# A change to a kernel

A Trainium2 kernel in Tile. Each change is traced through the code before it is run; then its result is given, and at the end why.

## The inputs

From the reference program:

~~~python
D_MODEL = 1024
BATCH = 1
SEQ = 512
DEPTH = 1
MOBA_HEADS = 8
MOBA_HEAD_DIM = 64
MOBA_BLOCK = 256
MOBA_TOPK = 3
MOBA_Q_CHUNK = 16
RET_HEADS = 8
RET_QK_DIM = 64
RET_V_DIM = 128
RET_CHUNK = 128
D_FF = 4 * D_MODEL
ROPE_THETA = 10000.0
EPS = 1e-6
MOBA_W = MOBA_HEADS * MOBA_HEAD_DIM
RET_QK_W = RET_HEADS * RET_QK_DIM
RET_V_W = RET_HEADS * RET_V_DIM
IN_SPLITS = (MOBA_W, MOBA_W, MOBA_W, RET_QK_W, RET_QK_W, RET_V_W, RET_V_W, D_MODEL, D_MODEL)
IN_WIDTH = 3 * MOBA_W + 2 * RET_QK_W + 2 * RET_V_W + 2 * D_MODEL
N_ADA = 6
kernel_name = "hybrid_moba_retention_adaln_block"
_drawn_inputs = setup_inputs
def setup_inputs(seed: int = 0) -> dict:
    key = jax.random.key(seed)
    ks = jax.random.split(key, 16)
    f32 = jnp.float32
    def nrm(k, shape, fan_in):
        return jax.random.normal(k, shape, f32) * (fan_in ** -0.5)
    return {
        "x": jax.random.normal(ks[0], (BATCH, SEQ, D_MODEL), f32),
        "c": jax.random.normal(ks[1], (BATCH, D_MODEL), f32),
        "ln1_w": 1.0 + 0.02 * jax.random.normal(ks[2], (DEPTH, D_MODEL), f32),
        "ln2_w": 1.0 + 0.02 * jax.random.normal(ks[3], (DEPTH, D_MODEL), f32),
        "w_ada": nrm(ks[4], (DEPTH, D_MODEL, N_ADA * D_MODEL), D_MODEL),
        "b_ada": 0.02 * jax.random.normal(ks[5], (DEPTH, N_ADA * D_MODEL), f32),
        "w_in": nrm(ks[6], (DEPTH, D_MODEL, IN_WIDTH), D_MODEL),
        "ret_gn_w": 1.0 + 0.02 * jax.random.normal(ks[7], (DEPTH, RET_V_W), f32),
        "w_moba_o": nrm(ks[8], (DEPTH, MOBA_W, D_MODEL), MOBA_W),
        "w_ret_o": nrm(ks[9], (DEPTH, RET_V_W, D_MODEL), RET_V_W),
        "w_out": nrm(ks[10], (DEPTH, D_MODEL, D_MODEL), D_MODEL),
        "w_ff1": nrm(ks[11], (DEPTH, D_MODEL, D_FF), D_MODEL),
        "w_ff2": nrm(ks[12], (DEPTH, D_FF, D_MODEL), D_FF),
        "final_norm_w": 1.0 + 0.02 * jax.random.normal(ks[13], (D_MODEL,), f32),
    }
def setup_inputs(seed=0):
    import zlib
    import numpy as np
    out = dict(_drawn_inputs(seed))
    spreads = {}
    factors = {'ln1_w': 5.173, 'ln2_w': 13.841, 'ret_gn_w': 21.781, 'final_norm_w': 7.516}
    for name, (base, spread) in spreads.items():
        noise = np.random.default_rng([zlib.crc32(name.encode()), seed]).standard_normal(out[name].shape)
        drawn = base * np.exp(spread * noise) if base else spread * noise
        out[name] = __import__('jax').numpy.asarray(drawn.astype(out[name].dtype))
    for name, factor in factors.items():
        out[name] = (out[name] * factor).astype(out[name].dtype)
    return out
~~~

## The kernel

This version passes the check below. Parts that the changes do not touch are left out, as marked.

~~~python
from collections import deque
from contextlib import ExitStack, nullcontext
import concourse.bass as bass
import concourse.tile as tile
from concourse import bass_utils, mybir
from concourse._compat import with_exitstack
F32 = mybir.dt.float32
F32R = mybir.dt.float32r
AF = mybir.ActivationFunctionType
ALU = mybir.AluOpType
AX = mybir.AxisListType
P = 128
D = 1024
S = 512
NT = S // P
NK = D // P
DFF = 4096
HD = 64
EPS = 1e-6
MQ, MK, MV, RQ, RK, RV, RG, GA, GR = 0, 512, 1024, 1536, 2048, 2560, 3584, 4608, 5632
@with_exitstack
def block_kernel(
# ... lines 23 to 29 left out
    b_ada: bass.AP,
    w_in: bass.AP,
    ret_gn_w: bass.AP,
    w_moba_o: bass.AP,
    w_ret_o: bass.AP,
    w_out: bass.AP,
    w_ff1: bass.AP,
    w_ff2: bass.AP,
    final_norm_w: bass.AP,
    k_rope: bass.AP,
    k_decay: bass.AP,
    k_cap: bass.AP,
    k_ident: bass.AP,
    out: bass.AP,
):
    nc = tc.nc
    w_ada, w_in, w_moba_o, w_ret_o, w_out, w_ff1, w_ff2 = (
        w[0] for w in (w_ada, w_in, w_moba_o, w_ret_o, w_out, w_ff1, w_ff2)
    )
    xs, outs = x[0], out[0]
    ACT, DVE, POOL, PE = nc.scalar, nc.vector, nc.gpsimd, nc.tensor
    dma = nc.sync.dma_start
    def pool(name, side="left"):
        stack = ExitStack()
        p = stack.enter_context(tc.tile_pool(name=name, bufs=1, side=side, reuse_waits="tile"))
        return stack, p
    psum = ctx.enter_context(tc.tile_pool(name="psum", bufs=1, space=bass.MemoryType.PSUM))
    def ps(tag):
        return psum.tile([P, 512], F32, name=f"ps_{tag}", tag=tag, bufs={"acc": 4, "S": 2, "PT": 1, "O": 1}[tag])
    g_stack, G = pool("G")
    ctx.enter_context(g_stack)
    h_stack, H = pool("H")
    hh = [H.tile([P, S], F32R, name=f"hh{j}", tag=f"hh{j}") for j in range(NK)]
    hl = [H.tile([P, S], F32R, name=f"hl{j}", tag=f"hl{j}") for j in range(NK)]
    z_stack, Z = pool("Z", "right")
    vm_stack, VM = pool("VM", "right")
    st_stack, ST = pool("start")
    ident = G.tile([P, P], F32, name="ident")
    dma(ident, k_ident)
    crow = ST.tile([8, P], F32, name="crow")
    dma(crow, c[0].rearrange("(a b) -> a b", b=P))
    params = ST.tile([72, P], F32, name="params")
    cap = G.tile([P, P], F32, name="cap")
    def load_params():
        for row, src in ((0, ln1_w), (8, ln2_w), (16, ret_gn_w), (24, b_ada)):
            n = src.shape[1] // P
            dma(params[row : row + n, :], src[0].rearrange("(a b) -> a b", b=P))
        dma(cap, k_cap)
    ones = G.tile([P, P], F32R, name="ones")
    ones32 = ST.tile([P, P], F32, name="ones32")
    POOL.memset(ones32, 1.0)
    DVE.tensor_copy(ones, ones32)
    mhalf = G.tile([P, 1], F32, name="mhalf")
    POOL.memset(mhalf, -0.5)
    epsc = G.tile([P, 1], F32, name="epsc")
    POOL.memset(epsc, EPS)
    c_ps = ps("O")
    PE.transpose(c_ps[:, :8], crow, ident[:8, :8])
    ccol = ST.tile([P, 8], F32, name="ccol")
    DVE.tensor_copy(ccol, c_ps[:, :8])
    csig = ST.tile([P, 8], F32, name="csig")
    ACT.activation(csig, ccol, AF.Sigmoid)
    cact = G.tile([P, 8], F32, name="cact")
    DVE.tensor_mul(cact, ccol, csig)
    cols = G.tile([P, 72], F32, name="cols")
    cols1 = G.tile([P, 72], F32, name="cols1")
    def param_columns():
        cols_ps = ps("O")
        PE.transpose(cols_ps[:, :72], params, ident[:72, :72])
        DVE.tensor_copy(cols, cols_ps[:, :72])
        DVE.tensor_scalar_add(cols1, cols, 1.0)
    def ln1c(j):
        return cols[:, j : j + 1]
    def ln2c(j):
        return cols[:, 8 + j : 9 + j]
    def gnc(j):
        return cols[:, 16 + j : 17 + j]
    def badac(i, j, plus1=False):
        return (cols1 if plus1 else cols)[:, 24 + 8 * i + j : 25 + 8 * i + j]
    pieces = [0]
    def load_raw(parts, width=1024):
        raw = G.tile([P, 1024], F32, name="raw", tag="raw", bufs=3)
        for view, src in parts:
            dma(view(raw), src)
        return raw
    def load_w(parts, width=1024, lo_engine=None, pool=G):
        raw = load_raw(parts)
        hi = pool.tile([P, 1024], F32R, name="whi", tag="whi", bufs=4 if pool is G else 2)
        lo = pool.tile([P, 1024], F32R, name="wlo", tag="wlo", bufs=4 if pool is G else 2)
        ACT.activation(hi[:, :width], raw[:, :width], AF.Copy)
        pieces[0] += 1
        eng = lo_engine or POOL
        eng.tensor_sub(lo[:, :width], raw[:, :width], hi[:, :width].bitcast(F32))
        return hi, lo
    def v3(t, n):
        return t.rearrange("p (k n) -> p k n", n=n)
    def rows(w, k0, nk, c0, n):
        return w[k0 * P : (k0 + nk) * P, c0 : c0 + n].rearrange("(k p) n -> p k n", p=P)
    def load_256(w, k0, c0):
        hi, lo = load_w([(lambda t: v3(t, 256), rows(w, k0, 4, c0, 256))])
        return v3(hi, 256), v3(lo, 256)
    def load_pair(w, k0, ca, cb):
        hi, lo = load_w(
            [
                (lambda t: v3(t, 256)[:, :, 0:P], rows(w, k0, 4, ca, P)),
                (lambda t: v3(t, 256)[:, :, P:256], rows(w, k0, 4, cb, P)),
            ]
        )
        return v3(hi, 256), v3(lo, 256)
    def load_512(w, k0, c0):
        hi, lo = load_w([(lambda t: v3(t, 512), rows(w, k0, 2, c0, 512))])
        return v3(hi, 512), v3(lo, 512)
    def mm3(o, lh, ll, rh, rl, first, last):
        PE.matmul(o, lh, rh, start=first, stop=False)
        PE.matmul(o, lh, rl, start=False, stop=False)
        PE.matmul(o, ll, rh, start=False, stop=last)
    def split(src, hi, lo, eh, el):
        if eh is ACT:
            ACT.activation(hi, src, AF.Copy)
        else:
            eh.tensor_copy(hi, src)
        return el.tensor_sub(lo, src, hi.bitcast(F32)).ins
    def token_rstd(work, ss, t, tag):
        r = work.tile([P, 2], F32, name="rstd", tag=tag, bufs=4)
        POOL.tensor_scalar(r[:, 0:1], ss, 1.0 / D, EPS, op0=ALU.mult, op1=ALU.add)
        POOL.tensor_tensor(r[:, 1:2], r[:, 0:1], mhalf, op=ALU.pow)
        return r[:, 1:2]
    def ada_cols(hi, lo, n0, dst):
        PE.matmul(dst, hi[:, n0 : n0 + P], ones[:, 0:2], start=True, stop=False)
        PE.matmul(dst, lo[:, n0 : n0 + P], ones[:, 0:2], start=False, stop=True)
    acc_mv = [ps("acc") for _ in range(NT)]
    acc_q0, acc_k0 = ps("S"), ps("S")
    wada_v = w_ada.rearrange("(k p) (i n) -> p k i n", p=P, n=D)
    def load_ada(j, parts=((0, 8),)):
        t = ST.tile([P, 8, 2, P], F32, name="wada", tag="wada", bufs=3)
        for k0, k1 in parts:
            for i in range(2):
                dma(t[:, k0:k1, i, :], wada_v[:, k0:k1, i, j * P : (j + 1) * P])
        return t
    xt = [ST.tile([P, D], F32, name=f"x{t}") for t in range(NT)]
    wada0 = load_ada(0)
    for t in range(NT):
        dma(xt[t], xs[t * P : (t + 1) * P, :])
        if t == 0:
            load_params()
    param_columns()
    for t in range(NT):
        sq = ST.tile([P, D], F32, name="sq", tag="sq", bufs=1)
        ss = ST.tile([P, 1], F32, name="ss", tag="ss", bufs=4)
# ... lines 179 to 181 left out
    def shift_scale(j, wa):
        acc = ST.tile([P, 256], F32, name="adaacc", tag="adaacc", bufs=2)
        wav = wa.rearrange("p k a n -> p k (a n)")
        DVE.tensor_scalar(acc, wav[:, 0, :], cact[:, 0:1], None, op0=ALU.mult)
        for k in range(1, 8):
            DVE.scalar_tensor_tensor(acc, wav[:, k, :], cact[:, k : k + 1], acc, op0=ALU.mult, op1=ALU.add)
        ahi = ST.tile([P, 256], F32R, name="adahi", tag="adahi", bufs=2)
        alo = ST.tile([P, 256], F32R, name="adalo", tag="adalo", bufs=2)
        split(acc, ahi, alo, ACT, DVE)
        cp = ps("O")
        ada_cols(ahi, alo, 0, cp[:, 0:2])
        ada_cols(ahi, alo, P, cp[:, 2:4])
        return cp
    def load_first(j):
        return load_w(
            [
                (lambda t: t[:, 0:512], w_in[j * P : (j + 1) * P, MV : MV + 512]),
                (lambda t: t[:, 512:640], w_in[j * P : (j + 1) * P, MQ : MQ + P]),
                (lambda t: t[:, 640:768], w_in[j * P : (j + 1) * P, MK : MK + P]),
            ],
            768,
            POOL,
        )
    def h_tile(j, cp):
        mod = ST.tile([P, 2], F32, name="mod", tag="mod", bufs=3)
        DVE.tensor_scalar(mod[:, 0:1], cp[:, 0:1], badac(0, j), None, op0=ALU.add)
        DVE.tensor_scalar(mod[:, 1:2], cp[:, 2:3], badac(1, j, True), ln1c(j), op0=ALU.add, op1=ALU.mult)
        tp = ps("PT")
        for t in range(NT):
            PE.transpose(tp[:, t * P : (t + 1) * P], xt[t][:, j * P : (j + 1) * P], ident)
        h32 = ST.tile([P, S], F32, name="h32", tag="h32", bufs=2)
        ACT.activation(h32, tp, AF.Identity, bias=mod[:, 0:1], scale=mod[:, 1:2])
        split(h32, hh[j], hl[j], ACT, DVE)
    w = load_first(0)
    ada = [wada0, load_ada(1)]
    cps = [shift_scale(0, ada[0])]
    ada.append(load_ada(2))
    cps.append(shift_scale(1, ada[1]))
    h_tile(0, cps[0])
    for j in range(NK):
        hi, lo = w
        if j + 3 < NK:
            ada.append(load_ada(j + 3))
        if j + 1 < NK:
            w = load_first(j + 1)
        if j + 2 < NK:
            cps.append(shift_scale(j + 2, ada[j + 2]))
        if j + 1 < NK:
            h_tile(j + 1, cps[j + 1])
        for t in range(NT):
            ts = slice(t * P, (t + 1) * P)
            mm3(acc_mv[t], hh[j][:, ts], hl[j][:, ts], hi[:, 0:512], lo[:, 0:512], j == 0, j == NK - 1)
        for a, c0 in ((acc_q0, 512), (acc_k0, 640)):
            mm3(a, hi[:, c0 : c0 + P], lo[:, c0 : c0 + P], hh[j], hl[j], j == 0, j == NK - 1)
    st_stack.close()
    a1_stack, A1 = pool("A1")
    def tmp32(name):
        tag, bufs = {
            "sw": ("rt", 2), "roped": ("rt", 2), "tmp": ("hd", 1), "osq": ("hd", 1), "sig": ("sig", 2),
        }.get(name, ("sig", 2))
        return A1.tile([P, S], F32, name=name, tag=tag, bufs=bufs)
    def proj_chunks(accs, ws, nk, bh, bl):
        for g, (hi, lo) in enumerate(ws):
            for i in range(2):
                if not accs[i:]:
                    accs.append(ps("acc"))
                cs = slice(i * P, (i + 1) * P)
                for k4 in range(4):
                    k = 4 * g + k4
                    mm3(accs[i], hi[:, k4, cs], lo[:, k4, cs], bh[k], bl[k], k == 0, k == nk - 1)
                yield
    def proj_256(w, c0, nk, bh, bl):
        accs = []
        for _ in proj_chunks(accs, [load_256(w, k0, c0) for k0 in range(0, nk, 4)], nk, bh, bl):
            pass
        return accs
    queue = deque()
    def fill(n):
        while n and queue:
            for task in list(queue)[:2]:
                if task not in primed:
                    primed.append(task)
                    next(task)
            if next(queue[0], "done") == "done":
                queue.popleft()
            else:
                n -= 1
    primed = []
    def project_256(w, c0, nk, bh, bl, end):
        ws = [load_256(w, k0, c0) for k0 in range(0, nk, 4)]
        yield
        accs, n = [], 0
        for _ in proj_chunks(accs, ws, nk, bh, bl):
            n += 1
            if n == nk // 2:
                end(accs)
            yield
    def project_pair(i):
        c0, c1 = (MQ, MK) if i < 4 else (RQ, RK)
        j = i % 4
        ws = [load_pair(w_in, k0, c0 + j * P, c1 + j * P) for k0 in (0, 4)]
        yield
        pair[i] = []
        yield from proj_chunks(pair[i], ws, NK, hh, hl)
    pair = {0: (acc_q0, acc_k0)}
    def rope(a, tab):
        sw, t = tmp32("sw"), tmp32("roped")
        for q0, q1 in ((0, 32), (32, 0), (64, 96), (96, 64)):
            ACT.activation(sw[q0 : q0 + 32, :], a[q1 : q1 + 32, :], AF.Copy)
        DVE.tensor_mul(t, a, tab[:, 0, :])
        POOL.tensor_mul(sw, sw, tab[:, 1, :])
        DVE.tensor_add(t, t, sw)
        return t
    def stack_q(t):
        q = A1.tile([P, 2, S], F32R, name="qs", tag="qs", bufs=2)
        for s in range(2):
            own, other = slice(64 * s, 64 * s + 64), slice(64 - 64 * s, 128 - 64 * s)
            DVE.tensor_copy(q[own, s, :], t[own, :])
            DVE.tensor_sub(q[other, s, :], t[own, :], q[own, s, :].bitcast(F32))
        return q
    def stack_k(t):
        kh = A1.tile([P, 2, S], F32R, name="kh", tag="kh", bufs=2)
        kl = A1.tile([P, S], F32R, name="kl", tag="kl", bufs=2)
        for s in range(2):
            own, other = slice(64 * s, 64 * s + 64), slice(64 - 64 * s, 128 - 64 * s)
            DVE.tensor_copy(kh[own, s, :], t[own, :])
            DVE.tensor_copy(kh[other, s, :], t[own, :])
            DVE.tensor_sub(kl[own, :], t[own, :], kh[own, s, :].bitcast(F32))
        return kh, kl
    def rope_table(i):
        tab = A1.tile([P, 2, S], F32, name="rope", tag="rope", bufs=1)
        dma(tab, k_rope[i].rearrange("a p s -> p a s"))
        return tab
    vm = []
    for t in range(NT):
        v = VM.tile([P, 8, P], F32R, name=f"vm{t}")
        src = acc_mv[t].rearrange("p (h d) -> p h d", d=HD)
        ACT.activation(v[:, :, 0:HD], src, AF.Copy)
        DVE.tensor_sub(v[:, :, HD:P], src, v[:, :, 0:HD].bitcast(F32))
        vm.append(v)
    ah, al = [None] * 4, [None] * 4
    qk = [None] * 8
    tabs = {}
    def rotate_q(i):
        qk[i] = [stack_q(rope(pair[i][0], tabs[i // 4]))]
    def rotate_k(i):
        qk[i] += stack_k(rope(pair[i][1], tabs[i // 4]))
        if i == 3:
            tabs[1] = rope_table(1)
    tabs[0] = rope_table(0)
    probs = [[None] * NT for _ in range(8)]
    def moba_scores(h, t):
        q, kh, kl = qk[h // 2]
        s, pb = h % 2, 64 * (h % 2)
        own = slice(pb, pb + 64)
        n = (t + 1) * P
        ts = slice(t * P, n)
        sc = ps("S")
        PE.matmul(sc[:, :n], q[:, s, ts], kh[:, s, :n], start=True, stop=False)
        PE.matmul(sc[:, :n], q[own, s, ts], kl[own, :n], start=False, stop=True)
        pr = A1.tile([P, S], F32, name="pr", tag="pr", bufs=4)
        st = A1.tile([P, 8], F32, name="stat", tag="stat", bufs=6)
        DVE.tensor_tensor(sc[:, ts], sc[:, ts], cap, op=ALU.min)
        if t >= 2:
            ACT.activation(pr[:, 0:256], sc[:, 0:256], AF.Copy, scale=1.0 / 256, accum_out=st[:, 0:1])
            DVE.tensor_scalar(st[:, 1:2], st[:, 0:1], 0.0, 0.0, op0=ALU.mult, op1=ALU.is_equal)
            DVE.tensor_scalar(st[:, 2:3], st[:, 1:2], -0.5, 2e38, op0=ALU.add, op1=ALU.mult)
            DVE.tensor_scalar(st[:, 3:4], st[:, 2:3], 3.4, None, op0=ALU.mult)
            DVE.tensor_scalar(sc[:, 0:256], sc[:, 0:256], st[:, 3:4], None, op0=ALU.min)
        DVE.tensor_reduce(st[:, 4:5], sc[:, :n], axis=AX.X, op=ALU.max)
        DVE.tensor_scalar(st[:, 5:6], st[:, 4:5], -0.125, None, op0=ALU.mult)
        ACT.activation(pr[:, :n], sc[:, :n], AF.Exp, bias=st[:, 5:6], scale=0.125, accum_out=st[:, 6:7])
        DVE.reciprocal(st[:, 7:8], st[:, 6:7])
        DVE.tensor_scalar(pr[:, :n], pr[:, :n], st[:, 7:8], None, op0=ALU.mult)
        probs[h][t] = pr
    def split_tiles(src, n, el):
        th = A1.tile([P, S], F32R, name="th", tag="th", bufs=2)
        tl = A1.tile([P, S], F32R, name="tl", tag="tl", bufs=2)
        last = split(src[:, :n], th[:, :n], tl[:, :n], ACT, el)
        return th, tl, last
    def moba_turn(h, kt):
        pt = ps("PT")
        for t in range(kt, NT):
            PE.transpose(pt[:, (t - kt) * P : (t - kt + 1) * P], probs[h][t][:, kt * P : (kt + 1) * P], ident)
        return split_tiles(pt, S - kt * P, DVE)
    attns = {}
    def moba_values(h, kt, o, th, tl):
        n = S - kt * P
        PE.matmul(o[:, kt * P :], vm[kt][:, h, :], th[:, :n], start=kt == 0, stop=False)
        PE.matmul(o[:, kt * P :], vm[kt][:, h, :], tl[:, :n], start=False, stop=kt == NT - 1)
        if kt < NT - 1:
            return
        p, s = divmod(h, 2)
        if s == 0:
            attns[p] = A1.tile([P, S], F32, name="attn", tag="attn_var", bufs=1)
        tmp = tmp32("tmp")
        ACT.activation(tmp[0:HD, :], o[64:128, :], AF.Copy)
        DVE.tensor_add(attns[p][64 * s : 64 * s + 64, :], o[0:64, :], tmp[0:HD, :])
        if s == 1:
            ah[p] = Z.tile([P, S], F32R, name=f"ah{p}", tag=f"a{p}")
            al[p] = Z.tile([P, S], F32R, name=f"al{p}", tag=f"a{p + 4}")
            split(attns[p], ah[p], al[p], DVE, POOL)
    vs = {}
    def ret_values(p):
        ws = [load_256(w_in, k0, RV + p * 256) for k0 in (0, 4)]
        yield
        vs[p] = []
        for t in range(NT):
            if t % 2 == 0:
                a = ps("acc")
            ts = slice(t * P, (t + 1) * P)
            for k in range(NK):
                hi, lo = (ws[k // 4][z][:, k % 4, :] for z in range(2))
                mm3(a[:, t % 2 * 256 : t % 2 * 256 + 256], hh[k][:, ts], hl[k][:, ts], hi, lo, k == 0, k == NK - 1)
            if t % 2:
                src = a.rearrange("p (t e) -> p t e", e=P)
                mu = A1.tile([P, 4], F32, name="mu", tag="mu", bufs=2)
                DVE.tensor_reduce(mu, src, axis=AX.X, op=ALU.add)
                DVE.tensor_scalar(mu, mu, -1.0 / P, None, op0=ALU.mult)
                v32 = tmp32("v32")
                v3d = v32.rearrange("p (t e) -> p t e", e=P)
                DVE.tensor_add(v3d, src, mu.rearrange("p (h o) -> p h o", o=1).to_broadcast([P, 4, P]))
                vh = Z.tile([P, S], F32R, name="vh", tag="v", bufs=8)
                vl = Z.tile([P, S], F32R, name="vl", tag="v", bufs=8)
                split(v32, vh, vl, ACT, POOL)
                vs[p].append((vh, vl))
            yield
    eh = A1.tile([P, 224], F32R, name="eh")
    es = A1.tile([P, 4], F32R, name="es")
    e32 = tmp32("e32")
    POOL.memset(e32, 0.0)
    POOL.memset(e32[:, 96:97], 1.0)
    for i in range(4):
        POOL.memset(e32[32 * i : 32 * i + 1, 256 + i : 257 + i], 1.0)
    DVE.tensor_copy(es, e32[:, 256:260])
    DVE.tensor_copy(eh, e32[:, 0:224])
    gate = [None] * 8
    def ret_gate(i2):
        def end(accs):
            for i, a in enumerate(accs):
                h = 2 * i2 + i
                gate[h] = Z.tile([P, S], F32, name=f"gate{h}", tag=f"z{h}")
                ACT.activation(gate[h], a, AF.Copy)
        return project_256(w_in, RG + i2 * 256, NK, hh, hl, end)
    def ret_silu(h):
        sig = tmp32("sig")
        ACT.activation(sig, gate[h], AF.Sigmoid)
        DVE.scalar_tensor_tensor(gate[h], gate[h], gnc(h), sig, op0=ALU.mult, op1=ALU.mult)
    def decay_table(h):
        dec = A1.tile([P, S], F32, name="dec", tag="dec", bufs=2)
        dma(dec, k_decay[h])
        return dec
    decs = {}
    def ret_scores(h, kt):
        q, kh, kl = qk[4 + h // 2]
        s, pb = h % 2, 64 * (h % 2)
        own = slice(pb, pb + 64)
        if kt == 0 and h < 7:
            decs[h + 1] = decay_table(h + 1)
        n = S - kt * P
        js = slice(kt * P, (kt + 1) * P)
        sc = ps("S")
        PE.matmul(sc[:, :n], kh[:, s, js], q[:, s, kt * P :], start=True, stop=False)
        PE.matmul(sc[:, :n], kl[own, js], q[own, s, kt * P :], start=False, stop=True)
        pr = A1.tile([P, S], F32, name="pr", tag="pr", bufs=4)
        DVE.tensor_mul(pr[:, :n], sc[:, :n], decs[h][:, :n])
        return split_tiles(pr, n, DVE)
    def ret_out(h, kt, o, th, tl):
        s, n = h % 2, S - kt * P
        vh, vl = (v[:, (kt % 2) * 256 + s * P : (kt % 2) * 256 + (s + 1) * P] for v in vs[h // 2][kt // 2])
        PE.matmul(o[:, kt * P :], vh, th[:, :n], start=kt == 0, stop=False)
        PE.matmul(o[:, kt * P :], vh, tl[:, :n], start=False, stop=False)
        PE.matmul(o[:, kt * P :], vl, th[:, :n], start=False, stop=kt == NT - 1)
        if kt < NT - 1:
            return None
        sq = tmp32("osq")
        ACT.activation(sq, o, AF.Square)
        DVE.tensor_mul(gate[h], gate[h], o)
        sh = A1.tile([P, S], F32R, name="sh", tag="pr", bufs=4)
        sl = A1.tile([P, S], F32R, name="sl", tag="pr", bufs=4)
        split(sq, sh, sl, ACT, DVE)
        return sh, sl
    def ret_variance(h, sh, sl):
        if h % 4 == 0:
            var[h // 4] = A1.tile([P, S], F32, name="var", tag="attn_var", bufs=1)
            POOL.memset(var[h // 4], 1.0)
        row = 32 * (h % 4)
        vp = ps("PT")
        pick = eh[:, 96 - row : 224 - row]
        PE.matmul(vp, pick, sh, start=True, stop=False)
        PE.matmul(vp, pick, sl, start=False, stop=True)
        ACT.activation(var[h // 4][row : row + 1, :], vp[row : row + 1, :], AF.Copy)
    var, rstd_rows = {}, {}
    zh, zl = [None] * 8, [None] * 8
    def ret_rstd(g):
        DVE.tensor_scalar(var[g], var[g], 1.0 / P, EPS, op0=ALU.mult, op1=ALU.add)
        ACT.activation(var[g], var[g], AF.Sqrt)
        DVE.reciprocal(var[g], var[g])
        rh = A1.tile([P, S], F32R, name="rh", tag="pr", bufs=4)
        rl = A1.tile([P, S], F32R, name="rl", tag="pr", bufs=4)
        split(var[g], rh, rl, ACT, DVE)
        rstd_rows[g] = rh, rl
    def ret_norm(h):
        rh, rl = rstd_rows[h // 4]
        pick = es[:, h % 4 : h % 4 + 1].to_broadcast([P, P])
        rp = ps("PT")
        PE.matmul(rp, pick, rh, start=True, stop=False)
        PE.matmul(rp, pick, rl, start=False, stop=True)
        zf = tmp32("zf")
        DVE.tensor_mul(zf, gate[h], rp)
        zh[h] = Z.tile([P, S], F32R, name=f"zh{h}", tag=f"z{h}")
        zl[h] = Z.tile([P, S], F32R, name=f"zl{h}", tag=f"a{h}")
        split(zf, zh[h], zl[h], ACT, POOL)
    mod2 = G.tile([P, 2, 8], F32, name="mod2")
    def ada_steps(work, which, eng, dst=None):
        todo = [(i, n0, k2) for i in which for n0 in range(0, D, 256) for k2 in range(4)]
        raws = []
        def load(step):
            i, n0, k2 = step
            raws.append(work.tile([P, 2, 256], F32, name="ada_raw", tag="ada_raw", bufs=2))
            dma(raws[-1], rows(w_ada, 2 * k2, 2, i * D + n0, 256))
        def finish(i, n0, hi, lo):
            cp = ps("acc")
            if dst is not None:
                PE.matmul(cp[:, 0:256], ones, hi, start=True, stop=False)
                PE.matmul(cp[:, 0:256], ones, lo, start=False, stop=True)
                DVE.tensor_add(dst[:, n0 : n0 + 256], dst[:, n0 : n0 + 256], cp[:, 0:256])
                return
            for n in range(2):
                ada_cols(hi, lo, n * P, cp[:, 2 * n : 2 * n + 2])
            for n in range(2):
                j = n0 // P + n
                col = cp[:, 2 * n : 2 * n + 1]
                if i == 3:
                    DVE.tensor_scalar(mod2[:, 0, j : j + 1], col, badac(3, j), None, op0=ALU.add)
                else:
                    DVE.tensor_scalar(mod2[:, 1, j : j + 1], col, badac(4, j, True), ln2c(j), op0=ALU.add, op1=ALU.mult)
        done = None
        for step in todo[:2]:
            load(step)
        after = yield
        for s_, (i, n0, k2) in enumerate(todo):
            raw = raws[s_]
            if k2 == 0:
                acc = work.tile([P, 256], F32, name="ada_acc", tag="ada_acc", bufs=1)
            with tc.issue_after(after) if after is not None else nullcontext():
                if k2 == 0:
                    eng.tensor_scalar(acc, raw[:, 0, :], cact[:, 0:1], None, op0=ALU.mult)
                else:
                    eng.scalar_tensor_tensor(
                        acc, raw[:, 0, :], cact[:, 2 * k2 : 2 * k2 + 1], acc, op0=ALU.mult, op1=ALU.add
                    )
                eng.scalar_tensor_tensor(
                    acc, raw[:, 1, :], cact[:, 2 * k2 + 1 : 2 * k2 + 2], acc, op0=ALU.mult, op1=ALU.add
                )
            if s_ + 2 < len(todo):
                load(todo[s_ + 2])
            if done:
                finish(*done)
                done = None
            if k2 == 3:
                hi = work.tile([P, 256], F32R, name="ada_hi", tag="ada_hi", bufs=1)
                lo = work.tile([P, 256], F32R, name="ada_lo", tag="ada_lo", bufs=1)
                split(acc, hi, lo, ACT, DVE)
                done = (i, n0, hi, lo)
            after = yield
        finish(*done)
    def advance(steps, after=None):
        try:
            steps.send(after)
        except StopIteration:
            pass
    def drain(steps):
        for _ in steps:
            pass
    ma, sgr = [None] * 8, [None] * 8
    def moba_out(i2):
        sig = []
        def gates(accs):
            for a in accs:
                sig.append(tmp32("sig"))
                ACT.activation(sig[-1], a, AF.Sigmoid)
        def outs_(accs):
            for i, a in enumerate(accs):
                ma[2 * i2 + i] = MA.tile([P, S], F32, name=f"ma{2 * i2 + i}")
                DVE.tensor_mul(ma[2 * i2 + i], sig[i], a)
        return (
            project_256(w_in, GA + i2 * 256, NK, hh, hl, gates),
            project_256(w_moba_o, i2 * 256, 4, ah, al, outs_),
        )
    def ret_sig(i2):
        def end(accs):
            for i, a in enumerate(accs):
                sgr[2 * i2 + i] = Z.tile([P, S], F32, name="sgr", tag="v", bufs=8)
                ACT.activation(sgr[2 * i2 + i], a, AF.Sigmoid)
        return project_256(w_in, GR + i2 * 256, NK, hh, hl, end)
    queue += [
        project_pair(1), ret_gate(0), project_pair(2), ret_gate(1), project_pair(3), ret_gate(2),
        project_pair(4), ret_values(0), ret_gate(3),
    ]
    rotate_q(0)
    rotate_k(0)
    for t in (3, 2, 1, 0):
        moba_scores(0, t)
        fill(1)
    for h in range(8):
        o = ps("O")
        for kt in range(NT):
            th, tl, _ = moba_turn(h, kt)
            if h < 7:
                moba_scores(h + 1, (3, 2, 1, 0)[kt])
            if h % 2 == 0 and kt == 0:
                rotate_q(h // 2 + 1)
            elif h % 2 == 0 and kt == 2:
                rotate_k(h // 2 + 1)
            fill(1)
            moba_values(h, kt, o, th, tl)
    vm_stack.close()
    ma_stack, MA = pool("MA", "right")
    queue += [project_pair(5), ret_values(1), *moba_out(0), *moba_out(1)]
    queue += [project_pair(6), ret_values(2), *moba_out(2), *moba_out(3)]
    queue += [project_pair(7), ret_values(3), *(ret_sig(i2) for i2 in range(4))]
    decs[0] = decay_table(0)
    background = ada_steps(A1, (3, 4), DVE)
    next(background)
    steps = [(h, kt) for h in range(8) for kt in range(NT)]
    ahead = ret_scores(0, 0)
    squares = None
    for i, (h, kt) in enumerate(steps):
        if kt == 0:
            o = ps("O")
            ret_silu(h)
        th, tl, _ = ahead
        if i + 1 < len(steps):
            ahead = ret_scores(*steps[i + 1])
        if squares is not None and kt == 0:
            ret_variance(h - 1, *squares)
        if h % 2 == 0 and kt == 3 and h < 6:
            rotate_q(5 + h // 2)
        elif h % 2 == 1 and kt == 1 and h < 6:
            rotate_k(5 + h // 2)
        if h == 4 and kt == 1:
            ret_rstd(0)
        if h == 5:
            ret_norm(kt)
        fill((3 if kt % 2 else 2) if h < 4 else 1)
        squares = ret_out(h, kt, o, th, tl)
        advance(background)
    ret_variance(7, *squares)
    fill(2)
    ret_rstd(1)
    fill(3)
    for h in range(4, 8):
        ret_norm(h)
        fill(1)
    fill(100)
    drain(background)
    a1_stack.close()
    m_stack, M = pool("M")
    g1 = M.tile([P, D], F32, name="g1")
    dma(g1, b_ada[0:1, 2 * D : 3 * D].to_broadcast([P, D]))
    mh = [M.tile([P, S], F32R, name=f"mh{j}") for j in range(NK)]
    ml = [M.tile([P, S], F32R, name=f"ml{j}") for j in range(NK)]
    a2_stack, A2 = pool("A2")
    merged = []
    def merge(i2):
        for i, a in enumerate(proj_256(w_ret_o, i2 * 256, NK, zh, zl)):
            k = 2 * i2 + i
            DVE.tensor_mul(sgr[k], sgr[k], a)
            m32 = A2.tile([P, S], F32, name="m32", tag="m32", bufs=2)
            DVE.tensor_add(m32, ma[k], sgr[k])
            merged.append(ACT.activation(mh[k], m32, AF.Copy).ins)
            DVE.tensor_sub(ml[k], m32, mh[k].bitcast(F32))
            advance(background)
            advance(background)
    wo0 = [ps("S"), ps("S"), ps("PT"), ps("O")]
    background = ada_steps(A2, (2,), DVE, g1)
    next(background)
    merge(0)
    for i2 in range(4):
        if i2 < 3:
            merge(i2 + 1)
        hi, lo = load_512(w_out, 2 * i2, 0)
        for k in (2 * i2, 2 * i2 + 1):
# ... lines 666 to 674 left out
    for t in range(NT):
        x2.append(B.tile([P, D], F32, name=f"x2_{t}"))
        dma(x2[t], xs[t * P : (t + 1) * P, :])
    g2 = B.tile([P, D], F32, name="g2")
    fw = B.tile([P, D], F32, name="fw")
# ... lines 680 to 682 left out
    h2h = H2.tile([P, NK, S], F32R, name="h2h")
    h2l = H2.tile([P, NK, S], F32R, name="h2l")
    w2_stack, W2 = pool("W2")
    def residual(work, t, half, a, g):
        hs = slice(half * 512, (half + 1) * 512)
        u = work.tile([P, 512], F32, name="u", tag="u", bufs=4)
        DVE.tensor_mul(u, a, g[:, hs])
        DVE.tensor_add(x2[t][:, hs], x2[t][:, hs], u)
    def load_late(k):
        raw = load_raw([(lambda t: t[:, 0:512], w_out[k * P : (k + 1) * P, 512:D])])
        hi = H.tile([P, 512], F32R, name=f"woh{k}", tag=f"hh{k}")
        lo = H.tile([P, 512], F32R, name=f"wol{k}", tag=f"hl{k}")
        with tc.issue_after(merged[4 + k // 2]):
            split(raw[:, 0:512], hi, lo, ACT, POOL)
        return hi, lo
# ... lines 698 to 700 left out
    for t in range(NT):
        ts = slice(t * P, (t + 1) * P)
        a = ps("acc")
# ... lines 704 to 707 left out
        y2 = W2.tile([P, D], F32, name="y2", tag="y2", bufs=2)
        ss = W2.tile([P, 1], F32, name="ss2", tag="ss2", bufs=2)
# ... lines 710 to 712 left out
        r = W2.tile([P, 2], F32, name="rs2", tag="rs2", bufs=2)
# ... lines 714 to 716 left out
        h32 = W2.tile([P, NK, P], F32, name="h2_32", tag="h2_32", bufs=2)
        for jg in range(2):
            tp = ps("S")
# ... lines 720 to 736 left out
    act = [FF.tile([P, S], F32, name=f"act{n}") for n in range(DFF // P)]
    def ff1_part(a, ws, i, cs):
        for k in range(NK):
            hi, lo = (ws[k // 4][z][:, k % 4, i * P : (i + 1) * P] for z in range(2))
            mm3(a[:, cs], hi, lo, h2h[:, k, cs], h2l[:, k, cs], k == 0, k == NK - 1)
    def ff1_end(a, n):
        r = FF.tile([P, S], F32, name="relu", tag="relu", bufs=2)
        ACT.activation(r, a, AF.Relu)
        POOL.tensor_mul(act[n], r, r)
    background = ada_steps(FF, (5,), DVE, g2)
# ... lines 747 to 749 left out
        accs = [ps("acc") for _ in range(2)]
# ... lines 751 to 768 left out
    yo = [[ps("acc") for _ in range(NT)], [ps("S"), ps("S"), ps("PT"), ps("O")]]
    nf = DFF // P
    LAST = 4
    def ff2_step(t, k, w, a, last=False):
        ts = slice(t * P, (t + 1) * P)
        (whi, wlo), (fh, fl) = w, a
        for half in range(2):
            hs = slice(half * 512, (half + 1) * 512)
            mm3(yo[half][t], fh[:, ts], fl[:, ts], whi[:, hs], wlo[:, hs], k == 0, last and half == 1)
    held = []
    for k in range(nf):
        w = load_w([(lambda t: t, w_ff2[k * P : (k + 1) * P, :])], pool=F2 if k >= nf - 2 else G)
        fh = F2.tile([P, S], F32R, name="fh", tag="fh", bufs=6)
        fl = F2.tile([P, S], F32R, name="fl", tag="fl", bufs=6)
# ... lines 783 to 788 left out
    def final(t, parts):
        ts = slice(t * P, (t + 1) * P)
        ss = F2.tile([P, 4], F32, name="ss3", tag="ss3", bufs=2)
        y = F2.tile([P, D], F32, name="y3", tag="y3", bufs=2)
        for i, (c0, c1) in enumerate(parts):
            cs, own = slice(c0, c1), c1 - c0 < 512
            a = ps("acc")[:, : c1 - c0] if own else yo[c0 // 512][t]
            for k, (whi, wlo), (fh, fl) in held:
                mm3(a, fh[:, ts], fl[:, ts], whi[:, cs], wlo[:, cs], own and k == nf - LAST, k == nf - 1)
            u = F2.tile([P, 512], F32, name="u3", tag="u", bufs=4)
# ... lines 799 to 809 left out
        def scale():
            r = F2.tile([P, 2], F32, name="rs3", tag="rs3", bufs=2)
            ACT.activation(r[:, 0:1], ss[:, len(parts) - 1 : len(parts)], AF.Sqrt, bias=ss[:, 0:1], scale=1.0 / D)
            DVE.reciprocal(r[:, 1:2], r[:, 0:1])
            o0, o1 = y[:, 0:512], y[:, 512:D]
            if t == NT - 1:
                DVE.tensor_scalar(o0, o0, r[:, 1:2], None, op0=ALU.mult)
            else:
                ACT.activation(o0, o0, AF.Copy, scale=r[:, 1:2])
            dma(outs[t * P : (t + 1) * P, 0:512], o0)
            ACT.activation(o1, o1, AF.Copy, scale=r[:, 1:2])
            (ACT.dma_start if t == NT - 1 else dma)(outs[t * P : (t + 1) * P, 512:D], o1)
# ... lines 822 to 830 left out
_INS = [
# ... lines 832 to 834 left out
_OUTS = [((1, 512, 1024), "float32")]
# ... lines 836 to 843 left out
    rope = np.zeros((2, 2, 128, 512), f)
# ... lines 845 to 847 left out
        rope[i, 0] = np.concatenate([co] * 4, 0)
        rope[i, 1] = np.concatenate([-si, si, -si, si], 0)
# ... lines 850 to 856 left out
def kernel(**inputs):
# ... lines 858 to 865 left out
    for name, a in (given | _constants()).items():
        arrays[f"in_{name}_dram"] = a
        args.append(nc.dram_tensor(f"in_{name}_dram", a.shape, _mybir.dt.from_np(a.dtype), kind="ExternalInput").ap())
    for i, (shape, dtype) in enumerate(_OUTS):
        dt = _mybir.dt.from_np(_np.dtype(dtype))
        args.append(nc.dram_tensor(f"out_{i}_dram", shape, dt, kind="ExternalOutput").ap())
# ... lines 872 to 877 left out
~~~

## The check

Each version is built for the chip and then run in the instruction-level simulator with its race detector on. The run must end, and the outputs must be finite and agree with the reference within bounds. A version can fail by a data race, a semaphore race, a deadlock, NaN or inf, wrong values, a read of memory that it has not written, or a refusal by the build. The simulator fills memory that was never written with NaN and refuses most reads of bytes that still belong to an earlier tile. Tile gives a tile its slot at its first write; tiles of one tag take their slots in the order in which the code first writes them, while other ready work may be reordered; a deadlock over slots is found when the kernel is built.

## Change 1, to the kernel above

~~~diff
--- before.py
+++ after.py
@@ -53,9 +53,17 @@
         stack = ExitStack()
         p = stack.enter_context(tc.tile_pool(name=name, bufs=1, side=side, reuse_waits="tile"))
         return stack, p
-    psum = ctx.enter_context(tc.tile_pool(name="psum", bufs=1, space=bass.MemoryType.PSUM))
+    banks = {}
+    def open_psum(name, **tags):
+        stack = ExitStack()
+        banks["pool"] = stack.enter_context(
+            tc.tile_pool(name=name, bufs=1, space=bass.MemoryType.PSUM, reuse_waits="tile")
+        )
+        banks["tags"] = tags
+        return stack
     def ps(tag):
-        return psum.tile([P, 512], F32, name=f"ps_{tag}", tag=tag, bufs={"acc": 4, "S": 2, "PT": 1, "O": 1}[tag])
+        return banks["pool"].tile([P, 512], F32, name=f"ps_{tag}", tag=tag, bufs=banks["tags"][tag])
+    psum = open_psum("psum1", acc=3, S=3, PT=1, O=1)
     g_stack, G = pool("G")
     ctx.enter_context(g_stack)
     h_stack, H = pool("H")
@@ -157,7 +165,7 @@
     def ada_cols(hi, lo, n0, dst):
         PE.matmul(dst, hi[:, n0 : n0 + P], ones[:, 0:2], start=True, stop=False)
         PE.matmul(dst, lo[:, n0 : n0 + P], ones[:, 0:2], start=False, stop=True)
-    acc_mv = [ps("acc") for _ in range(NT)]
+    acc_mv = [ps("acc"), ps("acc"), ps("acc"), ps("S")]
     acc_q0, acc_k0 = ps("S"), ps("S")
     wada_v = w_ada.rearrange("(k p) (i n) -> p k i n", p=P, n=D)
     def load_ada(j, parts=((0, 8),)):
@@ -255,7 +263,7 @@
         for _ in proj_chunks(accs, [load_256(w, k0, c0) for k0 in range(0, nk, 4)], nk, bh, bl):
             pass
         return accs
-    queue = deque()
+    queue, primed = deque(), []
     def fill(n):
         while n and queue:
             for task in list(queue)[:2]:
@@ -266,24 +274,28 @@
                 queue.popleft()
             else:
                 n -= 1
-    primed = []
+    def project(load, nk, bh, bl, end):
+        ws = [load(k0) for k0 in range(0, nk, 4)]
+        yield
+        for i in range(2):
+            a = ps("acc")
+            cs = slice(i * P, (i + 1) * P)
+            for k in range(nk):
+                hi, lo = ws[k // 4]
+                mm3(a, hi[:, k % 4, cs], lo[:, k % 4, cs], bh[k], bl[k], k == 0, k == nk - 1)
+                if k == nk - 1:
+                    end(i, a)
+                if k % 2:
+                    yield
     def project_256(w, c0, nk, bh, bl, end):
-        ws = [load_256(w, k0, c0) for k0 in range(0, nk, 4)]
-        yield
-        accs, n = [], 0
-        for _ in proj_chunks(accs, ws, nk, bh, bl):
-            n += 1
-            if n == nk // 2:
-                end(accs)
-            yield
+        return project(lambda k0: load_256(w, k0, c0), nk, bh, bl, end)
     def project_pair(i):
         c0, c1 = (MQ, MK) if i < 4 else (RQ, RK)
         j = i % 4
-        ws = [load_pair(w_in, k0, c0 + j * P, c1 + j * P) for k0 in (0, 4)]
-        yield
-        pair[i] = []
-        yield from proj_chunks(pair[i], ws, NK, hh, hl)
-    pair = {0: (acc_q0, acc_k0)}
+        return project(
+            lambda k0: load_pair(w_in, k0, c0 + j * P, c1 + j * P), NK, hh, hl,
+            lambda part, a: (rotate_k if part else rotate_q)(i, a),
+        )
     def rope(a, tab):
         sw, t = tmp32("sw"), tmp32("roped")
         for q0, q1 in ((0, 32), (32, 0), (64, 96), (96, 64)):
@@ -322,10 +334,10 @@
     ah, al = [None] * 4, [None] * 4
     qk = [None] * 8
     tabs = {}
-    def rotate_q(i):
-        qk[i] = [stack_q(rope(pair[i][0], tabs[i // 4]))]
-    def rotate_k(i):
-        qk[i] += stack_k(rope(pair[i][1], tabs[i // 4]))
+    def rotate_q(i, a):
+        qk[i] = [stack_q(rope(a, tabs[i // 4]))]
+    def rotate_k(i, a):
+        qk[i] += stack_k(rope(a, tabs[i // 4]))
         if i == 3:
             tabs[1] = rope_table(1)
     tabs[0] = rope_table(0)
@@ -393,6 +405,8 @@
             for k in range(NK):
                 hi, lo = (ws[k // 4][z][:, k % 4, :] for z in range(2))
                 mm3(a[:, t % 2 * 256 : t % 2 * 256 + 256], hh[k][:, ts], hl[k][:, ts], hi, lo, k == 0, k == NK - 1)
+                if k == 3:
+                    yield
             if t % 2:
                 src = a.rearrange("p (t e) -> p t e", e=P)
                 mu = A1.tile([P, 4], F32, name="mu", tag="mu", bufs=2)
@@ -417,11 +431,10 @@
     DVE.tensor_copy(eh, e32[:, 0:224])
     gate = [None] * 8
     def ret_gate(i2):
-        def end(accs):
-            for i, a in enumerate(accs):
-                h = 2 * i2 + i
-                gate[h] = Z.tile([P, S], F32, name=f"gate{h}", tag=f"z{h}")
-                ACT.activation(gate[h], a, AF.Copy)
+        def end(i, a):
+            h = 2 * i2 + i
+            gate[h] = Z.tile([P, S], F32, name=f"gate{h}", tag=f"z{h}")
+            ACT.activation(gate[h], a, AF.Copy)
         return project_256(w_in, RG + i2 * 256, NK, hh, hl, end)
     def ret_silu(h):
         sig = tmp32("sig")
@@ -557,55 +570,56 @@
     ma, sgr = [None] * 8, [None] * 8
     def moba_out(i2):
         sig = []
-        def gates(accs):
-            for a in accs:
-                sig.append(tmp32("sig"))
-                ACT.activation(sig[-1], a, AF.Sigmoid)
-        def outs_(accs):
-            for i, a in enumerate(accs):
-                ma[2 * i2 + i] = MA.tile([P, S], F32, name=f"ma{2 * i2 + i}")
-                DVE.tensor_mul(ma[2 * i2 + i], sig[i], a)
+        def gates(i, a):
+            sig.append(tmp32("sig"))
+            ACT.activation(sig[i], a, AF.Sigmoid)
+        def outs_(i, a):
+            ma[2 * i2 + i] = MA.tile([P, S], F32, name=f"ma{2 * i2 + i}")
+            DVE.tensor_mul(ma[2 * i2 + i], sig[i], a)
         return (
             project_256(w_in, GA + i2 * 256, NK, hh, hl, gates),
             project_256(w_moba_o, i2 * 256, 4, ah, al, outs_),
         )
     def ret_sig(i2):
-        def end(accs):
-            for i, a in enumerate(accs):
-                sgr[2 * i2 + i] = Z.tile([P, S], F32, name="sgr", tag="v", bufs=8)
-                ACT.activation(sgr[2 * i2 + i], a, AF.Sigmoid)
+        def end(i, a):
+            sgr[2 * i2 + i] = Z.tile([P, S], F32, name="sgr", tag="v", bufs=8)
+            ACT.activation(sgr[2 * i2 + i], a, AF.Sigmoid)
         return project_256(w_in, GR + i2 * 256, NK, hh, hl, end)
     queue += [
-        project_pair(1), ret_gate(0), project_pair(2), ret_gate(1), project_pair(3), ret_gate(2),
-        project_pair(4), ret_values(0), ret_gate(3),
+        project_pair(1), ret_gate(0), ret_gate(1), project_pair(2), ret_gate(2), project_pair(3), ret_gate(3),
+        project_pair(4), ret_values(0), ret_values(1),
     ]
-    rotate_q(0)
-    rotate_k(0)
+    rotate_q(0, acc_q0)
+    rotate_k(0, acc_k0)
+    pinned = tc.manual_schedule(engines={mybir.EngineType.PE})
+    pinned.__enter__()
+    fill(6)
     for t in (3, 2, 1, 0):
         moba_scores(0, t)
-        fill(1)
+        fill(2)
+    fill(2)
     for h in range(8):
         o = ps("O")
         for kt in range(NT):
             th, tl, _ = moba_turn(h, kt)
             if h < 7:
                 moba_scores(h + 1, (3, 2, 1, 0)[kt])
-            if h % 2 == 0 and kt == 0:
-                rotate_q(h // 2 + 1)
-            elif h % 2 == 0 and kt == 2:
-                rotate_k(h // 2 + 1)
-            fill(1)
+            fill(2)
             moba_values(h, kt, o, th, tl)
     vm_stack.close()
     ma_stack, MA = pool("MA", "right")
-    queue += [project_pair(5), ret_values(1), *moba_out(0), *moba_out(1)]
-    queue += [project_pair(6), ret_values(2), *moba_out(2), *moba_out(3)]
-    queue += [project_pair(7), ret_values(3), *(ret_sig(i2) for i2 in range(4))]
+    mo = [t for i2 in range(4) for t in moba_out(i2)]
+    gr = [ret_sig(i2) for i2 in range(4)]
+    queue += [
+        project_pair(5), *mo[0:4], project_pair(6), ret_values(2), *mo[4:6], project_pair(7), ret_values(3),
+        *mo[6:8], *gr,
+    ]
     decs[0] = decay_table(0)
     background = ada_steps(A1, (3, 4), DVE)
     next(background)
     steps = [(h, kt) for h in range(8) for kt in range(NT)]
     ahead = ret_scores(0, 0)
+    fill(2)
     squares = None
     for i, (h, kt) in enumerate(steps):
         if kt == 0:
@@ -614,28 +628,31 @@
         th, tl, _ = ahead
         if i + 1 < len(steps):
             ahead = ret_scores(*steps[i + 1])
-        if squares is not None and kt == 0:
-            ret_variance(h - 1, *squares)
-        if h % 2 == 0 and kt == 3 and h < 6:
-            rotate_q(5 + h // 2)
-        elif h % 2 == 1 and kt == 1 and h < 6:
-            rotate_k(5 + h // 2)
-        if h == 4 and kt == 1:
+        fill(1)
+        squares = ret_out(h, kt, o, th, tl)
+        fill((3 if kt else 1) if h < 6 else 1)
+        if kt == 0 and h:
+            ret_variance(h - 1, *last)
+        if kt == 3:
+            last = squares
+        if h == 4 and kt == 2:
             ret_rstd(0)
         if h == 5:
             ret_norm(kt)
-        fill((3 if kt % 2 else 2) if h < 4 else 1)
-        squares = ret_out(h, kt, o, th, tl)
         advance(background)
-    ret_variance(7, *squares)
     fill(2)
+    ret_variance(7, *last)
+    fill(4)
     ret_rstd(1)
-    fill(3)
+    fill(5)
     for h in range(4, 8):
         ret_norm(h)
-        fill(1)
+        fill(2)
     fill(100)
     drain(background)
+    pinned.__exit__(None, None, None)
+    psum.close()
+    ctx.enter_context(open_psum("psum2", acc=4, S=2, PT=1, O=1))
     a1_stack.close()
     m_stack, M = pool("M")
     g1 = M.tile([P, D], F32, name="g1")
~~~

### Trace

1. The diff in order.
 - `psum` becomes `open_psum("psum1", acc=3, S=3, PT=1, O=1)`: eight banks, with `reuse_waits="tile"`.
 - `acc_mv` takes three `acc` and one `S`; `acc_q0`, `acc_k0` take the other two `S`.
 - `project` replaces the body of `project_256`/`project_pair`, allocates one `acc` per half and calls `end(i, a)` per half.
 - `rotate_q`/`rotate_k` take the accumulator and run from the queue (tags `rt`, `qs`, `kh`, `kl`, `rope`).
 - `ret_values` gains a yield at `k == 3`.
 - `ret_gate`, `gates`, `outs_` and `ret_sig` become per-half callbacks (tags `z{h}`, `sig`, `v`, MA tiles).
 - Both queues are reordered; the fill counts change; PE is pinned by `manual_schedule`.
 - In the retention loop, `ret_variance`, `ret_rstd` and `ret_norm` move after the fills (tags `PT`, `pr`, `attn_var`, `sig`, `z`, `a`).
 - `psum1` closes and `psum2` opens with 4/2/1/1.

2. Banks. 3+3+1+1 = 8 banks of 2 KiB, and 4+2+1+1 = 8; the Trainium skill's PSUM page gives 8 banks per partition. During the first phase the six long accumulators fill `acc` and `S` exactly, while `shift_scale` uses `O` and `h_tile` uses `PT`. The next `S` tile is in `moba_scores(0, 3)`, after the `vm` copies and rotations have read the old ones. This closes.

3. Units per queued task. The priming `next(task)` consumes the first yield. `project` with nk=8 then yields at k=1,3,5,7 for two halves, which is 8 units; its `end` falls on units 4 and 8. With nk=4 it is 4 units, with ends on 2 and 4. `ret_values` gives two yields for each of four t, so 8. A "done" pops without decreasing `n`.

4. First queue: ten tasks of 8 units make 80. The fills are 6 + 4·2 + 2 + 32·2 = 80, so it empties exactly. Does a rotation overwrite a live `qs`/`kh`/`kl` slot (2 buffers)? Pair 2 ends at units 28 and 32; head h of the loop spends units 17+8h to 24+8h. The last score of head 1, using `qk[0]`, precedes unit 23. Pair 3 ends at 44/48, and `qk[1]` is last read before unit 39. Pair 4 ends at 60/64, and `qk[2]` is last read before unit 55. `tabs[1]` is loaded at unit 48, before pair 4 uses it. Each replacement follows the last access in the code, so this closes.

5. Second queue, with units: pair5 1-8; gates0 9-16; outs0 17-20; gates1 21-28; outs1 29-32; pair6 33-40; `ret_values(2)` 41-48; gates2 49-56; outs2 57-60; pair7 61-68; `ret_values(3)` 69-76; gates3 77-84; outs3 85-88; four `ret_sig` 89-120.
 The fills: 2 before the loop, then per step `fill(1)` and `fill((3 if kt else 1) if h < 6 else 1)`. Heads 0 to 5 use 2+4+4+4 = 14 units each. Head 0 has 3-16, head 1 17-30, head 4 59-72, head 5 73-86, head 6 87-94.

6. Rotations in this loop: pair6 ends at 36/40; `ret_scores(1, 3)`, the last reader of `qk[4]`, precedes unit 23; `ret_scores(4, 0)` comes before unit 55. Pair7 ends at 64/68 and is needed before unit 83. `v` slots: `ret_values(2)` writes at 44 and 48, after head 1 ended at 30; `ret_values(3)` at 72 and 76, after head 3 ended at 58. These close.

7. The `sig` tag has two buffers, shared by `sig`, `v32` and `zf`. `gates` holds both after unit 16, and `ret_silu(1)` comes next. Does it block? `outs0` releases `sig[0]` at unit 18, and no PE instruction before that needs `gate[1]`'s result. Its wait ends. After units 30 and 58 a slot has just been released. These cases close.

8. Tag `a{h}`: `ah[p]` uses `a{p}`, `al[p]` uses `a{p + 4}`, and `zl[h]` is `Z.tile(..., tag=f"a{h}")`, with the pool's single buffer. The readers of every `ah`/`al` are the `w_moba_o` projections, since each contracts k=0..3. The last is outs3, units 85-88; its second half, starting at unit 87, reads `ah[0]` again. `if h == 5: ret_norm(kt)` runs after units 74, 78, 82 and 86. So `zl[0]` and `zl[1]` are wanted while `ah[0]` and `ah[1]` still have readers to come. In the old order `moba_out(3)` stood before `project_pair(7)`; now `*mo[6:8]` stands after `ret_values(3)`. Does this only delay?

9. Follow the delay. `split(zf, zh[h], zl[h], ACT, POOL)` ends with POOL reading `zf` and writing `zl[h]`. POOL's subtraction for `zl[0]` waits for `ah[0]`, so `zf` of head 0 keeps a `sig` slot. `v32` at unit 76 uses the other and frees it; `zf` of head 1, after unit 78, takes it and is held the same way by `ah[1]`. Both `sig` slots are now held until the second half of outs3.

10. The consequences. gates3 ends its halves at units 80 and 84; each needs a `sig` tile to evacuate its `acc`, and neither can get one. Two `acc` banks stay occupied. outs3's first half (85-86) takes the third; its `DVE.tensor_mul(ma..., sig[i], a)` needs `sig[0]`, so that bank stays occupied too. outs3's second half begins with `a = ps("acc")`: all three are occupied. Its matmuls are the ones that would release `ah[0]` and `ah[1]`.

11. The cycle: outs3 second half ← an `acc` bank ← `sig[0]` or `sig[1]` of gates3 ← a `sig` slot ← `zf` 0 or 1 ← POOL's `zl[0]`/`zl[1]` ← `ah[0]`/`ah[1]` ← outs3 second half. PE pinning adds a second one: `ret_norm(3)` needs `PT`, held by `ret_norm(2)`'s `rp` until its `zf` gets a `sig` slot, and it precedes unit 87 on PE. Could reordering on ACT, DVE or POOL help? No member of the first cycle is a queue order. The one freedom is which tile takes a `sig` slot first, and the tag order is the code's: zf0, v32, zf1, then gates3.

12. The remaining places. `pr` (4 buffers) around `ret_rstd(0)`: at step (5,0) `rh`, `rl`, `sh`, `sl` fill it; `ret_variance(4)` frees two without needing the new score product, so that closes. `var[1]` is first written at (5,0), after `ret_rstd(0)` at (4,2). `sgr` 0 to 3 take the slots of `vs[2]`, finished with head 5; `sgr` 4 comes at unit 108, after head 7. `psum2` opens only after the drain.

13. Weighing. The slot cycle of steps 8 to 11 is fixed by the order of the code and met on every schedule, and slots are settled at the build, before any value is computed. The forecast is that the build will find a deadlock over the `sig`, `acc` and `a` tiles around head 5 of retention.

Verdict before the run: it deadlocks (chance of passing: 4 in 100).

### Result

The version deadlocked.

~~~text
DeadlockException: Deadlock detected!
Tile zl0_3727 (needed by I-3729, InstTensorTensor from kernel.py::159) is waiting for a slot of tag 'a0' of pool 'Z' (bufs=1); all of that tag's slots are held by ah0_1280.
Tile zl1_3812 (needed by I-3814, InstTensorTensor from kernel.py::159) is waiting for a slot of tag 'a1' of pool 'Z' (bufs=1); all of that tag's slots are held by ah1_1640.
Tile ada_hi_4104 (needed by I-4106, InstActivation from kernel.py::156) is waiting for a slot of tag 'ada_hi' (without tag= or offset=, a tile's tag is its name) of pool 'A1' (bufs=1); all of that tag's slots are held by ada_hi_3946.
Tile ada_raw_4145 (needed by I-4146, InstDMACopy from kernel.py::515) is waiting for a slot of tag 'ada_raw' (without tag= or offset=, a tile's tag is its name) of pool 'A1' (bufs=2); all of that tag's slots are held by ada_raw_4066, ada_raw_4102.
Tile ada_acc_4142 (needed by I-4143, InstTensorScalarPtr from kernel.py::542) is waiting for a slot of tag 'ada_acc' (without tag= or offset=, a tile's tag is its name) of pool 'A1' (bufs=1); all of that tag's slots are held by ada_acc_3985.
Tile sig_3843 (needed by I-3844, InstActivation from kernel.py::575) is waiting for a slot of tag 'sig' (without tag= or offset=, a tile's tag is its name) of pool 'A1' (bufs=2); all of that tag's slots are held by zf_3724, zf_3809.
Tile whi_4014 (needed by I-4016, InstActivation from kernel.py::127) is waiting for a slot of tag 'whi' (without tag= or offset=, a tile's tag is its name) of pool 'G' (bufs=4); all of that tag's slots are held by whi_3789, whi_3908, whi_3914, whi_4008.
Tile ps_PT_3933 (needed by I-3934, InstMatmult from kernel.py::501) is waiting for a slot of tag 'PT' of pool 'psum1' (bufs=1); all of that tag's slots are held by ps_PT_3858.
[cut]
~~~

## Trying a fix

Steps 8 to 11 found it: `zl0_3727` and `zl1_3812` wait for `ah0_1280` and `ah1_1640`, while `sig_3843` waits for `zf_3724` and `zf_3809`. The last `w_moba_o` projection must finish before `ret_norm(0)`, without delaying pair 7 past unit 82. The message is cut.

~~~diff
--- before.py
+++ after.py
@@ -612,6 +612,6 @@
     gr = [ret_sig(i2) for i2 in range(4)]
     queue += [
-        project_pair(5), *mo[0:4], project_pair(6), ret_values(2), *mo[4:6], project_pair(7), ret_values(3),
-        *mo[6:8], *gr,
+        project_pair(5), *mo[0:4], project_pair(6), ret_values(2), *mo[4:8], project_pair(7), ret_values(3),
+        *gr,
     ]
     decs[0] = decay_table(0)
~~~

gates3 takes units 61-68 and outs3 69-72, so every `ah` and `al` is free before `ret_norm(0)` after unit 74. Pair 7 rotates at 76 and 80, before `ret_scores(6, 0)` ahead of unit 83. `ret_values(3)` delivers at 84 and 88, before `ret_out(6, 0)` after 87 and `ret_out(6, 2)`. The total stays 120. The remaining risk is a later fault, such as one at the PSUM pool change, that the build had not reached. Chance of passing: 87 in 100.

The patched version passed the check.

The pass bears out the queue order as the fault, and the moved tasks cure it. The patched version was not run on a chip. The cause's "must finish before `ret_norm(0)`" is too strong: `zl0` may wait if no cycle closes. Given up: pair 7 and `ret_values(3)` come 12 units later. By the code, placing `*mo[6:8]` between those two is another candidate, untested.

## Why change 1 failed

The rule is that on a tag with a single buffer a tile waits for the slot until the holder's last use has run, and that wait is harmless only if this use does not itself depend on the waiting tile. `tag=f"a{h}"` sets the pairing here. The same `ret_norm` lines stood in the passing kernel, where `moba_out(3)` ended at unit 40 of that version's fills in the retention loop, the end of head 3.

On a chip. The build stops while the instructions are being ordered, so no program exists and nothing reaches a chip.

The trace in hindsight. The forecast of a deadlock was right. Steps 8, 9 and 11 decided it and hold: the `a{h}` slots are wanted from unit 74 on, before the readers at units 87 and 88.

The printed message confirms the `a0`, `a1`, `sig` and `PT` waits. Its printed part shows no `acc` wait, so the bank shortage of step 10 rests on the code alone. In the patched version `mo[7]` is issued by unit 72, before any `ret_norm`, so neither cycle can close.

To carry over. When a change reorders a work queue or its fill counts, count units to find when the last reader of each tile whose slot another name reuses is issued. Compare that with the new tile's first write, then follow what the stalled writer holds.
